# A change to a kernel

A Trainium2 kernel in raw Bass. Each change is traced through the code before it is run; then its result is given, and at the end why.

## The inputs

From the reference program:

~~~python
D_MODEL = 1024
BATCH = 1
SEQ = 256
DEPTH = 2
N_MEM = 256
HEAD_DIM = 64
MEM_HEADS = 4
MEM_WIDTH = MEM_HEADS * HEAD_DIM
MAIN_WIDTH = D_MODEL - MEM_WIDTH
GLA_HEADS = 4
GLA_DV = MAIN_WIDTH // GLA_HEADS
GLA_DK = GLA_DV // 2
GLA_LOWRANK = 16
GLA_TAU = 16.0
GLA_CHUNK = 64
SWA_HEADS = MAIN_WIDTH // HEAD_DIM
SWA_KV_HEADS = 4
WINDOW = 128
ROPE_DIM = HEAD_DIM // 4
ROPE_THETA = 500000.0
D_FF = 2816
N_EXPERTS = 8
TOP_K = 2
D_FF_EXPERT = 3584
EPS = 1e-6
N_LAYERS_A = (DEPTH + 1) // 2
N_LAYERS_B = DEPTH // 2
W_IN_A = 2 * GLA_HEADS * GLA_DK + MAIN_WIDTH + GLA_LOWRANK + MAIN_WIDTH + MEM_WIDTH
W_IN_B = SWA_HEADS * HEAD_DIM + 2 * SWA_KV_HEADS * HEAD_DIM + MEM_WIDTH
kernel_name = "hybrid_gla_swa_sink_memxattn_moe"
_drawn_inputs = setup_inputs
def setup_inputs(seed: int = 0) -> dict:
    key = jax.random.key(seed)
    ks = jax.random.split(key, 20)
    f32 = jnp.float32
    def w(k, shape, fan_in):
        return jax.random.normal(k, shape, f32) * (fan_in ** -0.5)
    def gain(k, shape):
        return 1.0 + 0.05 * jax.random.normal(k, shape, f32)
    x = jax.random.normal(ks[0], (BATCH, SEQ, D_MODEL), f32)
    mem = jax.random.normal(ks[1], (BATCH, N_MEM, D_MODEL), f32)
    offsets = jax.random.randint(ks[2], (BATCH, 1), 0, 4096, dtype=jnp.int32)
    positions = offsets + jnp.arange(SEQ, dtype=jnp.int32)[None, :]
    return {
        "x": x,
        "mem": mem,
        "positions": positions,
        "mix_norm": gain(ks[3], (DEPTH, D_MODEL)),
        "w_in_a": w(ks[4], (N_LAYERS_A, D_MODEL, W_IN_A), D_MODEL),
        "gla_gate_w": w(ks[5], (N_LAYERS_A, GLA_LOWRANK, GLA_HEADS * GLA_DK), GLA_LOWRANK),
        "gla_gate_b": 2.0 + 0.1 * jax.random.normal(ks[6], (N_LAYERS_A, GLA_HEADS * GLA_DK), f32),
        "gla_out_norm": gain(ks[7], (N_LAYERS_A, GLA_DV)),
        "w_in_b": w(ks[8], (N_LAYERS_B, D_MODEL, W_IN_B), D_MODEL),
        "swa_sinks": 0.5 * jax.random.normal(ks[9], (N_LAYERS_B, SWA_HEADS), f32),
        "mem_norm": gain(ks[10], (DEPTH, D_MODEL)),
        "w_mem_kv": w(ks[11], (DEPTH, D_MODEL, 2 * MEM_WIDTH), D_MODEL),
        "w_out": w(ks[12], (DEPTH, D_MODEL, D_MODEL), D_MODEL),
        "ffn_norm": gain(ks[13], (DEPTH, D_MODEL)),
        "ffn_w_gate_up": w(ks[14], (N_LAYERS_A, D_MODEL, 2 * D_FF), D_MODEL),
        "ffn_w_down": w(ks[15], (N_LAYERS_A, D_FF, D_MODEL), D_FF),
        "router_w": w(ks[16], (N_LAYERS_B, D_MODEL, N_EXPERTS), D_MODEL),
        "exp_w_gate_up": w(ks[17], (N_LAYERS_B, N_EXPERTS, D_MODEL, 2 * D_FF_EXPERT), D_MODEL),
        "exp_w_down": w(ks[18], (N_LAYERS_B, N_EXPERTS, D_FF_EXPERT, D_MODEL), D_FF_EXPERT),
        "final_norm": gain(ks[19], (D_MODEL,)),
    }
def setup_inputs(seed=0):
    import zlib
    import numpy as np
    out = dict(_drawn_inputs(seed))
    spreads = {}
    factors = {'swa_sinks': 4.684, 'mem_norm': 4.273}
    for name, (base, spread) in spreads.items():
        noise = np.random.default_rng([zlib.crc32(name.encode()), seed]).standard_normal(out[name].shape)
        drawn = base * np.exp(spread * noise) if base else spread * noise
        out[name] = __import__('jax').numpy.asarray(drawn.astype(out[name].dtype))
    for name, factor in factors.items():
        out[name] = (out[name] * factor).astype(out[name].dtype)
    return out
~~~

## The kernel

This version passes the check below. Parts that the changes do not touch are left out, as marked.

~~~python
import math
from contextlib import ExitStack
import numpy as np
import concourse.bass as bass
import concourse.mybir as mybir
F32 = mybir.dt.float32
F32R = mybir.dt.float32r
I32 = mybir.dt.int32
U32 = mybir.dt.uint32
ALU = mybir.AluOpType
ACT = mybir.ActivationFunctionType
AX = mybir.AxisListType
P = 128
D = 1024
KT = D // P
TOK = 256
TB = TOK // P
HD = 64
MEM_W = 256
MAIN_W = D - MEM_W
GH, GDV, GDK, LOWRANK = 4, 192, 96, 16
GQK = GH * GDK
GLA_TAU, GLA_CHUNK = 16.0, 64
WINDOW = 128
SH, SKV = 12, 4
# ... lines 26 to 30 left out
NE, F_EXP = 8, 3584
E_STEP = 512
E_STEPS = F_EXP // E_STEP
ROUNDS = TOK // P
EPS = 1e-6
MASKED = -1e30
RAW, SPLIT = 3, 6
UNIT = 2048
A_V, A_GLR, A_R, A_QM = 2 * GQK, 2 * GQK + MAIN_W, 2 * GQK + MAIN_W + LOWRANK, 2 * GQK + 2 * MAIN_W + LOWRANK
# ... lines 40 to 45 left out
U_EXP = U_OUT1 + 4
E_UNITS = 6 * E_STEPS
OUT_PAIRS = [3, 0, 1, 2]
Q_PAIRS = [(0, 3), (1, 4), (2, 5), (6, 9), (7, 10), (8, 11)]
def build(nc, x_in, mem_in, positions, mix_norm, w_in_a, gla_gate_w, gla_gate_b, gla_out_norm, w_in_b,
# ... lines 51 to 53 left out
    with ctx:
        place = [16512]
        def sb_at(name, shape, dt, offset):
            return nc.alloc_sbuf_tensor_at(name, shape, dt, offset=offset)
        def sb(name, shape, dt=F32):
            offset = place[0]
            place[0] += (int(np.prod(shape[1:])) * 4 + 31) // 32 * 32
            return sb_at(name, shape, dt, offset)
        def sem(name):
            return ctx.enter_context(nc.semaphore(name))
# ... lines 64 to 67 left out
        hT_at = place[0]
        hT = [sb("hT_hi", [P, KT, TOK], F32R), sb("hT_lo", [P, KT, TOK], F32R)]
# ... lines 70 to 74 left out
        ident = sb("ident", [P, P])
        cum_m = sb("cum_matrix", [P, P])
        rem_m = sb("rem_matrix", [P, P])
        causal = sb("causal_chunks", [P, P])
        before = sb("before_matrix", [P, P])
# ... lines 80 to 86 stand in the diff
        route = sb_at("route", [P, 256], F32, gate_w_at)
        gla_gain = sb("gla_gain", [P, GDV])
# ... lines 89 to 92 left out
        stats = sb("stats", [P, 64])
        rope_c = sb("rope_c", [P, 8, TB * ROPE_HALF])
        swa = sb("swa_stats", [P, 4, TB * SH])
        small = sb("small", [P, 64])
        route_u = sb("route_u", [P, TB, 8], U32)
        rounds_i = sb("rounds_i", [1, 1], I32)
        E0 = place[0]
        xn = sb_at("xn", [P, TB, D], F32, E0)
        z = sb_at("gla_z", [P, TB, A_QM], F32, E0)
        E1 = E0 + TB * A_QM * 4
        memn = sb_at("memn", [P, TB, D], F32, E1)
# ... lines 104 to 108 left out
        abs_g = sb_at("gla_abs_gate", [P, TB, GQK], F32, mT_at)
        ln_g = sb_at("gla_ln_gate", [P, TB, GQK], F32, mT_at + 3072)
        state = [sb_at(f"gla_state{i}", [GDK, GH, GDV], F32, mT_at + a) for i, a in enumerate((0, 3072, 8192))]
        mp = sb_at("mem_probs", [P, TB, 2, 2, TOK], F32, hT_at)
        mpT = sb_at("mem_probsT", [P, 2, 2, TB, TOK], F32, hT_at + 8192)
        squares = sb_at("gla_squares", [P, GDV], F32, hT_at + 8192)
        qdT = sb_at("gla_qT", [GDK, TB, GH, P], F32, hT_at)
        kdT = sb_at("gla_kT", [GDK, TB, GH, P], F32, hT_at + 4096)
        f_silu = [sb_at(f"ffn_silu{i}", [P, 2 * TOK], F32, E0 + 8192 + i * 2048) for i in range(2)]
        f_act = [sb_at(f"ffn_act{i}", [P, 2 * TOK], F32, E0 + 12288 + i * 2048) for i in range(2)]
        f_aT = [[sb_at(f"ffn_aT{i}_{h}", [P, 2, TOK], F32R, E0 + 16384 + i * 4096 + h * 2048) for h in range(2)]
                for i in range(2)]
        qk = sb_at("swa_qk", [P, TB, SH + SKV, HD], F32, E0)
        v_sb = vm[0]
        S = sb_at("swa_scores", [P, SH, 3 * P], F32, E0 + 8192)
# ... lines 124 to 140 stand in the diff
        out_written = sem("out_written")
        weights_landed = [sem(f"weights_landed{i}") for i in range(RAW)]
        weights_hi, weights_lo, weights_used = sem("weights_hi"), sem("weights_lo"), sem("weights_used")
        consts = sem("consts")
# ... lines 145 to 150 stand in the diff
        kv_act, kv_dve = sem("kv_act"), sem("kv_dve")
# ... lines 152 to 159 left out
        gdec, gturn, gturned = sem("gla_decayed"), sem("gla_qk_turned"), sem("gla_qkT_ready")
# ... lines 161 to 167 stand in the diff
        f_hi, f_lo = sem("ffn_aT_hi"), sem("ffn_aT_lo")
# ... lines 169 to 173 left out
        sout = sem("swa_out")
# ... lines 175 to 181 stand in the diff
        e_turned, e_hi, e_lo = sem("expert_turned"), sem("expert_aT_hi"), sem("expert_aT_lo")
        e_y_hi, e_y_lo = sem("expert_y_hi"), sem("expert_y_lo")
        scattered, x_added = sem("scattered"), sem("x_added")
# ... lines 185 to 204 left out
        def qk_pieces(t, half, b):
            src = b[:].rearrange("p (h d) -> p h d", d=HD)
# ... lines 207 to 212 left out
        def _(sp):
# ... lines 214 to 231 left out
                load(n + 2, U_FFN + 4, rows[j - 1])
# ... lines 233 to 244 stand in the diff
                            src = exp_w_gate_up[0, e, k0 * P:(k0 + 4) * P, cols]
                            load(n + i, slot_n + i, src.rearrange("(k p) c -> p k c", p=P))
                    gate_up(base, U_EXP, 0)
                    with sp.Fori(1, E_STEPS) as j:
                        n = sp.snap(base + j * 6 - 2)
                        gate_up(n, U_EXP + 4, j)
                        load(n + 4, U_EXP + 8, down[e, j - 1, 0])
# ... lines 252 to 257 stand in the diff
        @block.gpsimd
        def _(pool):
            count = [0]
            def then(ins):
                count[0] += 1
                ins.then_inc(pool_chain, 1)
                pool.wait_ge(pool_chain, count[0])
# ... lines 265 to 293 left out
            select(window[:, P:2 * P], ALU.is_ge, MASKED, -1, -1, 1)
# ... lines 295 to 302 stand in the diff
            tr = nc.tensor.transpose
            def passes(psum, st, mv, first, last):
# ... lines 305 to 310 left out
            def to_T(src, call, waits):
# ... lines 312 to 600 left out
            mm(bank[4][:, 0:NE], ones[:], mask[1], start=False, stop=True).then_inc(ranks, 1)
            def expert_gate_up(i, n, m):
                for h in range(2):
                    u = unit(n + 2 * i + h, 4, E_STEP, m)
                    for k in range(4):
                        ins = passes(bank[i][:], [a[:, 4 * h + k, 0:P] for a in hT], [a[:, k, :] for a in u],
                                     h == 0 and k == 0, h == 1 and k == 3)
                    ins.then_inc(weights_used, 1)
            def expert_turn():
# ... lines 610 to 672 stand in the diff
            fed = [0]
            def split(n, m=0, words=UNIT):
                act.wait_ge(weights_landed[n % RAW], m * 32 + 16 * (n // RAW + 1))
                if not isinstance(m, int) or n >= SPLIT:
                    act.wait_ge(weights_used, m * 6 + (n - SPLIT + 1))
                A(whi[n % SPLIT][:, 0:words], raw[n % RAW][:, 0:words], ACT.Copy).then_inc(weights_hi, 1)
            def feed(count):
                for _ in range(count):
                    split(fed[0], 0, size(fed[0]))
                    fed[0] += 1
            chain = [0]
            def then(ins):
# ... lines 685 to 698 stand in the diff
                    for i in range(2):
                        k = 2 * b + i
                        ins = A(dst[:, k, :], bank[4 + b][:, i * TOK:(i + 1) * TOK], ACT.Copy,
                                scale=gains[:, gain_col + k:gain_col + k + 1])
                    ins.then_inc(turned_hi, 1)
            def chunk_out(dst, b, last_unit, s=proj_act):
                act.wait_ge(weights_used, last_unit + 1)
                A(dst, b, ACT.Copy).then_inc(s, 1)
            def qk_out(half, b, last_unit):
                act.wait_ge(weights_used, last_unit + 1)
# ... lines 709 to 711 left out
            def mem_attention(l):
                for t in range(TB):
                    act.wait_ge(mmax, 2 * l + t + 1)
                    for par in range(2):
                        for i in range(2):
                            c = 4 * t + 2 * par + i
                            ins = A(mp[:, t, par, i, :], bank[1 + 2 * t + par][:, i * TOK:(i + 1) * TOK], ACT.Exp,
                                    bias=small[:, 8 + c:9 + c], scale=HD ** -0.5,
                                    accum_out=small[:, 16 + c:17 + c])
                            ins.then_inc(mprob, 1)
                for t in range(TB):
                    for par in range(2):
                        act.wait_ge(mturn, 4 * l + 2 * t + par + 1)
                        src = bank[(5, 6, 7, 0)[2 * t + par]][:].rearrange("p (i m s) -> p i m s", i=2, m=2)
# ... lines 726 to 729 left out
                A(mT[0][:, 6:8, :].rearrange("p a b -> p (a b)"), bank[1][:], ACT.Copy).then_inc(mout_hi, 1)
            def main_hi(b, waits):
                waits()
                A(mT[0][:, 2 * b:2 * b + 2, :].rearrange("p a b -> p (a b)"), bank[4 + b][:],
                  ACT.Copy).then_inc(mainT_hi, 1)
            def y_out(b0, last_unit):
                act.wait_ge(weights_used, last_unit + 1)
                for h in range(2):
# ... lines 738 to 747 stand in the diff
            feed(2)
            act.wait_ge(weights_used, U_KV0 + 2)
# ... lines 750 to 790 left out
            for t in range(TB):
                A(z[:, t, A_R:A_QM], z[:, t, A_R:A_QM], ACT.Silu).then_inc(silu_r, 1)
            for i in range(4):
                act.wait_ge(gturn, i + 1)
                dst = (qdT, kdT)[i % 2]
                A(dst[:, i // 2].rearrange("p h s -> p (h s)"), bank[2 + i][0:GDK, :], ACT.Copy).then_inc(gturned, 1)
            for t in range(TB):
                act.wait_ge(go, t + 1)
                for b in range(2):
                    o = o_sb[:, t, 2 * b:2 * b + 2, :]
# ... lines 801 to 817 stand in the diff
                if done is not None:
                    act.wait_ge(f_act_ready, done)
                A(f_silu[par][:], bank[2 * par][:], ACT.Silu).then_inc(f_silu_ready, 1)
            def ffn_hi(par, steps_done):
                act.wait_ge(f_act_ready, steps_done + 1)
                A(f_aT[par][0][:].rearrange("p a b -> p (a b)"), f_act[par][:], ACT.Copy).then_inc(f_hi, 1)
# ... lines 824 to 837 left out
            assert fed[0] == U_B0 - 1 + SPLIT
            feed(1)
# ... lines 840 to 846 stand in the diff
            A(rope_c[:, 2], rope_c[:, 2], ACT.Sin).then_inc(sincos, 1)
            feed(2)
# ... lines 849 to 860 left out
            for t in range(TB):
                for h in range(SH):
                    s = S[:, h, 0:P] if t == 0 else S[:, h, P:3 * P]
                    A(s, s, ACT.Exp, bias=swa[:, 1, t * SH + h:t * SH + h + 1],
                      accum_out=swa[:, 2, t * SH + h:t * SH + h + 1]).then_inc(sprob, 1)
# ... lines 866 to 868 left out
            for h in range(0, SH, 2):
# ... lines 870 to 872 left out
                A(spT[h % 4][:], bank[2][:, 0:3 * P], ACT.Copy).then_inc(spturned_a, 1)
# ... lines 874 to 877 left out
            y_out(0, U_OUT1 + 3)
# ... lines 879 to 936 stand in the diff
            MUL, ADD, SUB = ALU.mult, ALU.add, ALU.subtract
            fed = [0]
            def split(n, m=0, words=UNIT):
                dve.wait_ge(weights_hi, m * 6 + (n + 1))
                V.tensor_tensor(wlo[n % SPLIT][:, 0:words], raw[n % RAW][:, 0:words],
                                whi[n % SPLIT][:, 0:words].bitcast(F32), SUB).then_inc(weights_lo, 1)
            def feed(count):
                for _ in range(count):
                    split(fed[0], 0, size(fed[0]))
                    fed[0] += 1
            chain = [0]
            def then(ins):
                chain[0] += 1
                ins.then_inc(dve_chain, 1)
# ... lines 951 to 957 stand in the diff
            def turned_lo_of(dst, call, gain_col):
# ... lines 959 to 1074 left out
            for t in range(TB):
                dve.wait_ge(silu_r, t + 1)
                r = z[:, t, A_R:A_QM].rearrange("p (h v) -> p h v", h=GH)
                ins = V.tensor_tensor(r, r, gla_gain[:].unsqueeze(1).broadcast_to([P, GH, GDV]), MUL)
                then(ins)
# ... lines 1080 to 1086 stand in the diff
                                                 z[:, t, A_R + h * GDV:A_R + (h + 1) * GDV], MUL, MUL)
                ins.then_inc(onorm, 1)
            for b in range(3):
                main_lo(b, 0)
            feed(4)
            y_out(0, U_OUT0 + 3)
            V.sem_inc(f_act_ready, 1)
            normalise(xn, x, 4, 3)
            turned_lo_of(hT, 3, 32)
            def ffn_act(par, up_unit, m, done):
                dve.wait_ge(weights_used, m * 6 + (up_unit + 1))
# ... lines 1098 to 1178 left out
            for t in range(TB):
# ... lines 1180 to 1184 left out
                V.tensor_tensor(s, s, den.unsqueeze(2).broadcast_to([P, SH, P * (t + 1)]), MUL).then_inc(snorm, 1)
# ... lines 1186 to 1191 left out
                    main_lo(h // 4 - 1, 1)
# ... lines 1193 to 1206 stand in the diff
            then(ins)
# ... lines 1208 to 1214 left out
            V.tensor_tensor(route[:, 32:34].unsqueeze(2), top[:, :, 1:2], top[:, :, 0:1], SUB).then_inc(gap_ready, 1)
# ... lines 1216 to 1244 left out
            for t in range(TB):
                for r in range(ROUNDS):
                    c = 96 + 16 * t + NE * r
                    ins = V.scalar_tensor_tensor(route[:, c:c + 8], bank[2 + t][:, 0:NE], 1.0 - P * r,
                                                 route[:, 64 + NE * t:72 + NE * t], ADD, MUL)
            then(ins)
# ... lines 1251 to 1312 stand in the diff
            ins.then_inc(normed, 1)
# ... lines 1314 to 1331 left out
~~~

## The check

Each version is built for the chip and then run in the instruction-level simulator with its race detector on. The run must end, and the outputs must be finite and agree with the reference within bounds. A version can fail by a data race, a semaphore race, a deadlock, NaN or inf, wrong values, a read of memory that it has not written, or a refusal by the build. The simulator fills memory that was never written with NaN and refuses most reads of bytes that still belong to an earlier tile. The race detector takes semaphore waits and drains, with what follows from them, as order. Queue order serves between TensorE's matmuls and transposes, except in the row-tile case below; on another engine it does not order a compute instruction's write after an earlier compute instruction's read, whatever the distance. It also counts as data races, when nothing orders them, two engines on one PSUM bank and 32-partition quadrant, reads included; two matmuls from different row tiles of one tiling mode into one bank and quadrant; and two Pool instructions in which different Q7 cores both read or both write the same 16 partitions, the cores being counted from each operand's start partition. A wait on an engine's compute instruction covers its earlier compute instructions. Most reads of SBUF or PSUM bytes last written under another tensor's name are refused, padding included.

## Change 1, to the kernel above

~~~diff
--- before.py
+++ after.py
@@ -80,7 +80,6 @@
         ones = sb("ones", [P, P])
         window = sb("window_mask", [P, 3 * P])
         iota = sb("iota", [P, P])
-        zeros = sb("zeros", [P, P], F32R)
         gains = sb("gains", [P, 48])
         gate_w_at = place[0]
         gate_w = sb("gate_w", [LOWRANK + 1, GQK])
@@ -124,17 +123,16 @@
         rope = [sb_at(f"rope{i}", [P, TB, SH + SKV, ROPE_HALF], F32, E0 + 8192 + i * 1024) for i in range(4)]
         qkT = sb_at("swa_qkT", [P, KT, TOK], F32, hT_at)
         spT = [sb_at(f"swa_probsT{i}", [P, 3 * P], F32, E0 + i * 1536) for i in range(4)]
-        xs = [sb_at("xn_hi", [P, TB, D], F32R, E0 + 8192), sb_at("xn_lo", [P, TB, D], F32R, E0 + 16384)]
-        pick = sb_at("pick", [P, TB, P], F32R, E0)
-        pickT = sb_at("pickT", [P, TOK], F32R, E0 + 1024)
-        e_silu = sb_at("expert_silu", [P, E_STEP], F32, E0 + 2048)
-        e_act = sb_at("expert_act", [P, E_STEP], F32, E0 + 4096)
+        pick = sb_at("pick", [P, TB, P], F32, E0 + 8192)
+        pickT = sb_at("pickT", [P, TOK], F32R, E0 + 9216)
+        e_silu = sb_at("expert_silu", [P, E_STEP], F32, E0 + 10240)
+        e_act = sb_at("expert_act", [P, E_STEP], F32, E0 + 12288)
         e_aT = [hT[h][:, 0:4, P:TOK] for h in range(2)]
         y_s = [mT[h][:, 0:4, :].rearrange("p a b -> p (a b)") for h in range(2)]
         final_gain = sb_at("final_gain", [P, D], F32, mT_at + 8192 + 4096)
-        out_sb = sb_at("out_sb", [P, TB, D], F32, E0 + 8192)
+        out_sb = sb_at("out_sb", [P, TB, D], F32, E0 + 14336)
         assert E1 + 9216 <= 229368, E0
-        o_sb = sb_at("gla_o", [P, TB, A_QM], F32, E0)[:, :, 0:MAIN_W].rearrange("p t (h v) -> p t h v", h=GH)
+        o_sb = z[:, :, 0:MAIN_W].rearrange("p t (h v) -> p t h v", h=GH)
         bank = [ctx.enter_context(nc.psum_tensor(f"bank{i}", [P, 512], F32)) for i in range(8)]
         x_loaded, mem_loaded, params_loaded = sem("x_loaded"), sem("mem_loaded"), sem("params_loaded")
         final_gain_loaded = sem("final_gain_loaded")
@@ -145,6 +143,7 @@
         pool_chain, act_chain, dve_chain = sem("pool_chain"), sem("act_chain"), sem("dve_chain")
         gains_turned, gains_ready = sem("gains_turned"), sem("gains_ready")
         root_ready = sem("root_ready")
+        squares_ready = sem("squares_ready")
         normed = sem("normed")
         turned = sem("turned")
         turned_hi, turned_lo = sem("turned_hi"), sem("turned_lo")
@@ -161,7 +160,7 @@
         gattn, gattn_ready = sem("gla_attn_done"), sem("gla_attn_ready")
         gkv, gstate = sem("gla_kv"), sem("gla_state")
         go, go_act, go_dve = sem("gla_o_done"), sem("gla_o_act"), sem("gla_o_dve")
-        silu_r, oroot, onorm = sem("silu_r"), sem("gla_o_root"), sem("gla_o_normed")
+        silu_r, osquares, oroot, onorm = sem("silu_r"), sem("gla_o_squares"), sem("gla_o_root"), sem("gla_o_normed")
         mainT, mainT_hi, mainT_lo = sem("mainT"), sem("mainT_hi"), sem("mainT_lo")
         y_act, y_dve = sem("y_act"), sem("y_dve")
         f_silu_ready, f_act_ready = sem("ffn_silu_ready"), sem("ffn_act_ready")
@@ -175,7 +174,6 @@
         router_hi, router_lo, logits = sem("router_hi"), sem("router_lo"), sem("logits")
         gap_ready, gap_exp = sem("gap_ready"), sem("gap_exp")
         mask_ready, ranks, routed = sem("mask_ready"), sem("ranks"), sem("routed")
-        xs_hi, xs_lo = sem("xs_hi"), sem("xs_lo")
         pick_made, pick_turned, pickT_ready = sem("pick_made"), sem("pick_turned"), sem("pickT_ready")
         gathered, gath_hi, gath_lo = sem("gathered"), sem("gathered_hi"), sem("gathered_lo")
         e_silu_ready, e_act_ready = sem("expert_silu"), sem("expert_act")
@@ -233,12 +231,10 @@
             load(U_B0 - 1, U_B0 - 1, wdn[F_DENSE - F_STEP:F_DENSE, :].rearrange("(k p) c -> p k c", p=P))
             for i, src in enumerate(tail):
                 load(U_B0 + i, U_B0 + i, src)
-            sp.wait_ge(routed, 1)
-            rounds = sp.value_load(rounds_i[0:1, 0:1], min_val=1, max_val=ROUNDS)
             down = exp_w_down[0].rearrange("e (j u k p) c -> e j u p k c", u=2, k=2, p=P)
-            with sp.Fori(0, rounds) as r:
+            def load_experts(r):
                 with sp.Fori(0, NE) as e:
-                    base = sp.snap(r * (NE * E_UNITS) + e * E_UNITS + U_EXP)
+                    base = sp.snap(e * E_UNITS + (r * NE * E_UNITS + U_EXP))
                     def gate_up(n, slot_n, j):
                         for i, (c0, k0) in enumerate(((0, 0), (0, 4), (F_EXP, 0), (F_EXP, 4))):
                             cols = bass.ds(j * E_STEP + c0, E_STEP)
@@ -252,6 +248,11 @@
                         load(n + 5, U_EXP + 9, down[e, j - 1, 1])
                     load(base + (E_UNITS - 2), U_EXP + E_UNITS - 2, down[e, E_STEPS - 1, 0])
                     load(base + (E_UNITS - 1), U_EXP + E_UNITS - 1, down[e, E_STEPS - 1, 1])
+            load_experts(0)
+            sp.wait_ge(routed, 1)
+            rounds = sp.value_load(rounds_i[0:1, 0:1], min_val=1, max_val=ROUNDS)
+            with sp.If(rounds > 1):
+                load_experts(1)
             sp.wait_ge(normed, 6)
             sp.dma_start(out[0].rearrange("(t p) d -> p t d", p=P), out_sb[:]).then_inc(out_written, 16)
             sp.wait_ge(out_written, 16)
@@ -295,8 +296,17 @@
             select(window[:, 2 * P:3 * P], ALU.is_ge, MASKED, 0, 1, -1)
             then(pool.iota(iota[:], pattern=[[1, P]], base=0, channel_multiplier=0,
                            allow_small_or_imprecise_dtypes=True))
-            then(pool.memset(zeros[:].bitcast(F32), 0.0))
             pool.memset(ones[:], 1.0).then_inc(consts, 1)
+            def inverse_root(sums, n, ready):
+                then(pool.tensor_scalar(sums, sums, 1.0 / n, EPS, ALU.mult, ALU.add))
+                pool.tensor_scalar(sums, sums, -0.5, None, ALU.pow).then_inc(ready, 1)
+            for i in range(6):
+                pool.wait_ge(squares_ready, TB * (i + 1))
+                inverse_root(stats[:, 2 * i:2 * i + 2], D, root_ready)
+                if i == 1:
+                    for t in range(TB):
+                        pool.wait_ge(osquares, GH * (t + 1))
+                        inverse_root(small[:, 40 + 4 * t:44 + 4 * t], GDV, oroot)
         @block.tensor
         def _(pe):
             mm = nc.tensor.matmul
@@ -610,63 +620,68 @@
                 for i in range(4):
                     ins = tr(bank[2][:, i * P:(i + 1) * P], e_act[:, i * P:(i + 1) * P], ident[:])
                 ins.then_inc(e_turned, 1)
-            def expert_down(n, m, last):
+            def expert_down(n, m, first, last):
                 for i in range(2):
                     u = unit(n + i, 2, D, m)
                     for k in range(2):
                         for h in range(2):
                             ins = passes(bank[3 + h][:], [a[:, 2 * i + k, :] for a in e_aT],
-                                         [a[:, k, h * 512:(h + 1) * 512] for a in u], False,
-                                         last and i == 1 and k == 1)
+                                         [a[:, k, h * 512:(h + 1) * 512] for a in u],
+                                         first and i == 0 and k == 0, last and i == 1 and k == 1)
                     ins.then_inc(weights_used, 1)
-            pe.wait_ge(xs_lo, 1)
+            def gather(count):
+                pe.wait_ge(pick_made, count)
+                for k in range(KT):
+                    for b in range(TB):
+                        ins = mm(bank[6 + k // 4][:, k % 4 * P:(k % 4 + 1) * P], xn[:, b, k * P:(k + 1) * P],
+                                 pick[:, b, :], start=(b == 0), stop=(b == 1))
+                    if k % 4 == 3:
+                        ins.then_inc(gathered, 1)
+            def first_gate(count, n, m):
+                pe.wait_ge(gath_lo, count * 2)
+                expert_gate_up(0, n, m)
+            def middle_step(s, m, first):
+                pe.wait_ge(e_silu_ready, s)
+                expert_gate_up(0, U_EXP + 4, m)
+                pe.wait_ge(e_act_ready, s)
+                expert_turn()
+                expert_gate_up(1, U_EXP + 4, m)
+                pe.wait_ge(e_lo, s)
+                expert_down(U_EXP + 8, m, first, False)
+            gather(1)
+            first_gate(1, U_EXP, 0)
             pe.wait_ge(routed, 1)
             rounds = pe.value_load(rounds_i[0:1, 0:1], min_val=1, max_val=ROUNDS)
-            with pe.Fori(0, rounds) as r:
-                with pe.Fori(0, NE) as e:
-                    t = pe.snap(r * NE + e)
-                    steps = pe.snap(t * E_STEPS)
-                    pe.wait_ge(pick_made, t + 1)
+            total = pe.snap(rounds * NE)
+            with pe.Fori(0, total) as t:
+                steps = pe.snap(t * E_STEPS)
+                expert_gate_up(1, U_EXP, steps)
+                pe.wait_ge(x_added, t * 4 + 1)
+                for b in range(TB):
+                    ins = tr(bank[2][:, b * P:(b + 1) * P], pick[:, b, :], ident[:])
+                ins.then_inc(pick_turned, 1)
+                pe.wait_ge(pickT_ready, t + 1)
+                middle_step(pe.snap(steps + 1), steps, True)
+                with pe.Fori(2, E_STEPS - 1) as j:
+                    middle_step(pe.snap(steps + j), pe.snap(steps + (j - 1)), False)
+                middle_step(pe.snap(steps + (E_STEPS - 1)), pe.snap(steps + (E_STEPS - 2)), False)
+                pe.wait_ge(e_act_ready, steps + E_STEPS)
+                expert_turn()
+                with pe.If(total > t + 1):
+                    gather(t + 2)
+                pe.wait_ge(e_lo, steps + E_STEPS)
+                expert_down(U_EXP + E_UNITS - 2, steps, False, True)
+                with pe.If(total > t + 1):
+                    first_gate(t + 2, U_EXP + E_UNITS, steps)
+                for h in range(2):
+                    pe.wait_ge(e_y_lo, t * 2 + (h + 1))
                     for b in range(TB):
-                        ins = tr(bank[2][:, b * P:(b + 1) * P], pick[:, b, :].bitcast(F32), ident[:])
-                    ins.then_inc(pick_turned, 1)
-                    for k in range(KT):
-                        for b in range(TB):
-                            for i in range(2):
-                                ins = mm(bank[6 + k // 4][:, k % 4 * P:(k % 4 + 1) * P],
-                                         xs[i][:, b, k * P:(k + 1) * P], pick[:, b, :],
-                                         start=(b == 0 and i == 0), stop=(b == 1 and i == 1))
-                        if k % 4 == 3:
-                            ins.then_inc(gathered, 1)
-                    for h in range(2):
-                        mm(bank[3 + h][:], zeros[:], xs[0][:, 0, 0:512], start=True, stop=False)
-                    pe.wait_ge(gath_lo, t * 2 + 2)
-                    expert_gate_up(0, U_EXP, steps)
-                    expert_gate_up(1, U_EXP, steps)
-                    with pe.Fori(1, E_STEPS) as j:
-                        s = pe.snap(steps + j)
-                        m = pe.snap(steps + (j - 1))
-                        pe.wait_ge(e_silu_ready, s)
-                        expert_gate_up(0, U_EXP + 4, m)
-                        pe.wait_ge(e_act_ready, s)
-                        expert_turn()
-                        expert_gate_up(1, U_EXP + 4, m)
-                        pe.wait_ge(e_lo, s)
-                        expert_down(U_EXP + 8, m, False)
-                    pe.wait_ge(e_act_ready, steps + E_STEPS)
-                    expert_turn()
-                    pe.wait_ge(e_lo, steps + E_STEPS)
-                    expert_down(U_EXP + E_UNITS - 2, steps, True)
-                    pe.wait_ge(pickT_ready, t + 1)
-                    for h in range(2):
-                        pe.wait_ge(e_y_lo, t * 2 + (h + 1))
-                        for b in range(TB):
-                            o = bank[(0, 1, 6, 7)[2 * h + b]]
-                            mm(o[:], pickT[:, b * P:(b + 1) * P], y_s[0][:, h * 512:(h + 1) * 512],
-                               start=True, stop=False)
-                            ins = mm(o[:], pickT[:, b * P:(b + 1) * P], y_s[1][:, h * 512:(h + 1) * 512],
-                                     start=False, stop=True)
-                            ins.then_inc(scattered, 1)
+                        o = bank[(6, 7, 5, 2)[2 * h + b]]
+                        mm(o[:], pickT[:, b * P:(b + 1) * P], y_s[0][:, h * 512:(h + 1) * 512],
+                           start=True, stop=False)
+                        ins = mm(o[:], pickT[:, b * P:(b + 1) * P], y_s[1][:, h * 512:(h + 1) * 512],
+                                 start=False, stop=True)
+                        ins.then_inc(scattered, 1)
         @block.scalar
         def _(act):
             A = nc.scalar.activation
@@ -685,14 +700,10 @@
                 chain[0] += 1
                 ins.then_inc(act_chain, 1)
                 act.wait_ge(act_chain, chain[0])
-            def root_mean_square(src, junk, col):
+            def sum_squares(src, junk, col):
                 for t in range(TB):
                     A(junk[:, t, :], src[:, t, :], ACT.Square,
-                      accum_out=stats[:, col + t:col + t + 1]).then_inc(act_chain, 1)
-                chain[0] += 2
-                act.wait_ge(act_chain, chain[0])
-                A(stats[:, col:col + 2], stats[:, col:col + 2], ACT.Sqrt, bias=EPS,
-                  scale=1.0 / D).then_inc(root_ready, 1)
+                      accum_out=stats[:, col + t:col + t + 1]).then_inc(squares_ready, 1)
             def turned_hi_of(dst, call, gain_col):
                 for b in range(4):
                     act.wait_ge(turned, 4 * call + b + 1)
@@ -738,10 +749,10 @@
                     A(x[:, 0, h * 512:(h + 1) * 512], bank[b0 + h][:], ACT.Copy).then_inc(y_act, 1)
             act.wait_ge(consts, 1)
             act.wait_ge(mem_loaded, 16)
-            root_mean_square(memn, xn, 0)
+            sum_squares(memn, xn, 0)
             feed(1)
             act.wait_ge(x_loaded, 16)
-            root_mean_square(x, xn, 2)
+            sum_squares(x, xn, 2)
             feed(5)
             act.wait_ge(gains_ready, 1)
             turned_hi_of(mT[0], 0, 16)
@@ -801,17 +812,14 @@
                     then(A(o, bank[2 * t + b][:, 0:2 * GDV].rearrange("p (h v) -> p h v", h=2), ACT.Copy))
                     for h in range(2):
                         c = 40 + 4 * t + 2 * b + h
-                        ins = A(squares[:], o[:, h, :], ACT.Square, accum_out=small[:, c:c + 1])
-                        then(ins)
-                A(small[:, 40 + 4 * t:44 + 4 * t], small[:, 40 + 4 * t:44 + 4 * t], ACT.Sqrt, bias=EPS,
-                  scale=1.0 / GDV).then_inc(oroot, 1)
+                        A(squares[:], o[:, h, :], ACT.Square, accum_out=small[:, c:c + 1]).then_inc(osquares, 1)
             for b in range(3):
                 main_hi(b, lambda: act.wait_ge(mainT, b + 1))
             feed(4)
             y_out(0, U_OUT0 + 3)
             act.wait_ge(y_act, 2)
             act.wait_ge(y_dve, 2)
-            root_mean_square(x, xn, 4)
+            sum_squares(x, xn, 4)
             turned_hi_of(hT[0], 3, 32)
             def ffn_silu(par, last_unit, m, done):
                 act.wait_ge(weights_used, m * 6 + (last_unit + 1))
@@ -840,7 +848,7 @@
             y_out(4, U_B0 - 1)
             act.wait_ge(y_act, 4)
             act.wait_ge(y_dve, 4)
-            root_mean_square(x, xn, 6)
+            sum_squares(x, xn, 6)
             turned_hi_of(hT[0], 4, 8)
             act.wait_ge(angles, 1)
             A(rope_c[:, 1], rope_c[:, 0], ACT.Sin).then_inc(sincos, 1)
@@ -879,58 +887,68 @@
             act.dma_start(final_gain[:], final_norm.partition_broadcast(P)).then_inc(final_gain_loaded, 16)
             act.wait_ge(y_act, 6)
             act.wait_ge(y_dve, 6)
-            root_mean_square(x, xn, 8)
+            sum_squares(x, xn, 8)
+            feed(2)
             turned_hi_of(hT[0], 5, 40)
             act.wait_ge(params_loaded, 16 * 9)
             A(router[0][:].rearrange("p k e -> p (k e)"), router_raw[:].rearrange("p k e -> p (k e)"),
               ACT.Copy).then_inc(router_hi, 1)
-            for t in range(TB):
-                ins = A(xs[0][:, t, :], xn[:, t, :], ACT.Copy)
-            ins.then_inc(xs_hi, 1)
+            feed(2)
             act.wait_ge(gap_ready, 1)
             A(route[:, 32:34], route[:, 32:34], ACT.Exp).then_inc(gap_exp, 1)
+            feed(2)
+            assert fed[0] == U_EXP + SPLIT
+            def gathered_hi(count):
+                for b in range(2):
+                    act.wait_ge(gathered, count * 2 + (b - 1))
+                    for k in range(4):
+                        ins = A(hT[0][:, 4 * b + k, 0:P], bank[6 + b][:, k * P:(k + 1) * P], ACT.Copy,
+                                scale=gains[:, 40 + 4 * b + k:41 + 4 * b + k])
+                    ins.then_inc(gath_hi, 1)
+            def down_hi(s):
+                act.wait_ge(e_turned, s)
+                A(e_aT[0], bank[2][:].rearrange("p (a b) -> p a b", a=4), ACT.Copy).then_inc(e_hi, 1)
+            def middle_step(m, s, splits):
+                for i in range(2):
+                    split(U_EXP + 10 + i, m)
+                down_hi(s)
+                act.wait_ge(weights_used, m * 6 + (U_EXP + 6))
+                act.wait_ge(e_act_ready, s)
+                A(e_silu[:], bank[0][:], ACT.Silu).then_inc(e_silu_ready, 1)
+                for i in range(2, splits):
+                    split(U_EXP + 10 + i, m)
+            gathered_hi(1)
             act.wait_ge(routed, 1)
             rounds = act.value_load(rounds_i[0:1, 0:1], min_val=1, max_val=ROUNDS)
-            with act.Fori(0, rounds) as r:
-                with act.Fori(0, NE) as e:
-                    t = act.snap(r * NE + e)
-                    steps = act.snap(t * E_STEPS)
-                    act.wait_ge(pick_turned, t + 1)
-                    A(pickT[:], bank[2][:, 0:TOK], ACT.Copy).then_inc(pickT_ready, 1)
-                    for b in range(2):
-                        act.wait_ge(gathered, t * 2 + (b + 1))
-                        for k in range(4):
-                            ins = A(hT[0][:, 4 * b + k, 0:P], bank[6 + b][:, k * P:(k + 1) * P], ACT.Copy,
-                                    scale=gains[:, 40 + 4 * b + k:41 + 4 * b + k])
-                        ins.then_inc(gath_hi, 1)
-                    for i in range(SPLIT):
-                        split(U_EXP + i, steps)
-                    for i in range(2):
-                        split(U_EXP + SPLIT + i, steps)
-                    act.wait_ge(weights_used, steps * 6 + (U_EXP + 2))
-                    A(e_silu[:], bank[0][:], ACT.Silu).then_inc(e_silu_ready, 1)
-                    for i in range(2, 4):
-                        split(U_EXP + SPLIT + i, steps)
-                    def step(m, s, splits):
-                        for i in range(2):
-                            split(U_EXP + 10 + i, m)
-                        act.wait_ge(e_turned, s)
-                        A(e_aT[0], bank[2][:].rearrange("p (a b) -> p a b", a=4), ACT.Copy).then_inc(e_hi, 1)
-                        act.wait_ge(weights_used, m * 6 + (U_EXP + 6))
-                        act.wait_ge(e_act_ready, s)
-                        A(e_silu[:], bank[0][:], ACT.Silu).then_inc(e_silu_ready, 1)
-                        for i in range(2, splits):
-                            split(U_EXP + 10 + i, m)
-                    with act.Fori(1, E_STEPS - 1) as j:
-                        step(act.snap(steps + (j - 1)), act.snap(steps + j), 6)
-                    step(act.snap(steps + (E_STEPS - 2)), act.snap(steps + (E_STEPS - 1)), 2)
-                    act.wait_ge(e_turned, steps + E_STEPS)
-                    A(e_aT[0], bank[2][:].rearrange("p (a b) -> p a b", a=4), ACT.Copy).then_inc(e_hi, 1)
-                    act.wait_ge(weights_used, steps * 6 + (U_EXP + E_UNITS))
-                    for h in range(2):
-                        A(y_s[0][:, h * 512:(h + 1) * 512], bank[3 + h][:], ACT.Copy).then_inc(e_y_hi, 1)
-            act.wait_ge(x_added, rounds * (NE * 4))
-            root_mean_square(x, xn, 10)
+            total = act.snap(rounds * NE)
+            with act.Fori(0, total) as t:
+                steps = act.snap(t * E_STEPS)
+                for i in range(2):
+                    split(U_EXP + SPLIT + i, steps)
+                A(e_silu[:], bank[0][:], ACT.Silu).then_inc(e_silu_ready, 1)
+                act.wait_ge(pick_turned, t + 1)
+                A(pickT[:], bank[2][:, 0:TOK], ACT.Copy).then_inc(pickT_ready, 1)
+                for i in range(2, 4):
+                    split(U_EXP + SPLIT + i, steps)
+                with act.Fori(1, E_STEPS - 1) as j:
+                    middle_step(act.snap(steps + (j - 1)), act.snap(steps + j), 6)
+                middle_step(act.snap(steps + (E_STEPS - 2)), act.snap(steps + (E_STEPS - 1)), 2)
+                with act.If(total > t + 1):
+                    split(U_EXP + E_UNITS, steps)
+                    split(U_EXP + E_UNITS + 1, steps)
+                down_hi(steps + E_STEPS)
+                with act.If(total > t + 1):
+                    split(U_EXP + E_UNITS + 2, steps)
+                    gathered_hi(t + 2)
+                    split(U_EXP + E_UNITS + 3, steps)
+                act.wait_ge(weights_used, steps * 6 + (U_EXP + E_UNITS))
+                for h in range(2):
+                    A(y_s[0][:, h * 512:(h + 1) * 512], bank[3 + h][:], ACT.Copy).then_inc(e_y_hi, 1)
+                with act.If(total > t + 1):
+                    split(U_EXP + E_UNITS + 4, steps)
+                    split(U_EXP + E_UNITS + 5, steps)
+            act.wait_ge(x_added, rounds * (NE * 4) + 1)
+            sum_squares(x, xn, 10)
         @block.vector
         def _(dve):
             V = nc.vector
@@ -951,7 +969,6 @@
                 dve.wait_ge(dve_chain, chain[0])
             def normalise(dst, src, col, count):
                 dve.wait_ge(root_ready, count)
-                then(V.reciprocal(stats[:, col:col + 2], stats[:, col:col + 2]))
                 for t in range(TB):
                     ins = V.tensor_scalar(dst[:, t, :], src[:, t, :], stats[:, col + t:col + t + 1], None, MUL)
                 ins.then_inc(normed, 1)
@@ -1080,7 +1097,6 @@
             for t in range(TB):
                 dve.wait_ge(oroot, t + 1)
                 c = 40 + 4 * t
-                then(V.reciprocal(small[:, c:c + 4], small[:, c:c + 4]))
                 for h in range(GH):
                     o = o_sb[:, t, h, :]
                     ins = V.scalar_tensor_tensor(o, o, small[:, c + h:c + h + 1],
@@ -1193,14 +1209,12 @@
             main_lo(2, 1)
             y_out(0, U_OUT1 + 3)
             normalise(xn, x, 8, 5)
+            feed(2)
             turned_lo_of(hT, 5, 40)
             dve.wait_ge(router_hi, 1)
             V.tensor_tensor(router[1][:].rearrange("p k e -> p (k e)"), router_raw[:].rearrange("p k e -> p (k e)"),
                             router[0][:].bitcast(F32).rearrange("p k e -> p (k e)"), SUB).then_inc(router_lo, 1)
-            dve.wait_ge(xs_hi, 1)
-            for t in range(TB):
-                ins = V.tensor_tensor(xs[1][:, t, :], xn[:, t, :], xs[0][:, t, :].bitcast(F32), SUB)
-            ins.then_inc(xs_lo, 1)
+            feed(2)
             dve.wait_ge(logits, 1)
             for t in range(TB):
                 ins = V.tensor_copy(route[:, NE * t:NE * (t + 1)], bank[t][:, 0:NE])
@@ -1251,62 +1265,84 @@
             then(V.tensor_scalar(route[:, 96:128], route[:, 96:128], 1.0, None, SUB))
             then(V.tensor_reduce(route[0:1, 38:39], bank[4][0:1, 0:NE], AX.X, ALU.max))
             V.tensor_scalar(rounds_i[:], route[0:1, 38:39], float(P), 1.0, ALU.is_gt, ADD).then_inc(routed, 1)
+            def make_pick(t):
+                for b in range(TB):
+                    c = t + (96 + 16 * b)
+                    slot = route[:, c:c + 1] if isinstance(t, int) else route[:, bass.ds(c, 1)]
+                    ins = V.tensor_scalar(pick[:, b, :], iota[:], slot, None, ALU.is_equal)
+                ins.then_inc(pick_made, 1)
+            def gathered_lo(count):
+                for b in range(2):
+                    dve.wait_ge(gath_hi, count * 2 + (b - 1))
+                    for k in range(4):
+                        ins = V.scalar_tensor_tensor(
+                            hT[1][:, 4 * b + k, 0:P], bank[6 + b][:, k * P:(k + 1) * P],
+                            gains[:, 40 + 4 * b + k:41 + 4 * b + k], hT[0][:, 4 * b + k, 0:P].bitcast(F32),
+                            MUL, SUB)
+                    ins.then_inc(gath_lo, 1)
+            def activate(s, up_unit, m):
+                dve.wait_ge(weights_used, m * 6 + (up_unit + 1))
+                dve.wait_ge(e_silu_ready, s)
+                V.tensor_tensor(e_act[:], e_silu[:], bank[1][:], MUL).then_inc(e_act_ready, 1)
+            def down_lo(s):
+                dve.wait_ge(e_hi, s)
+                V.tensor_tensor(e_aT[1], bank[2][:].rearrange("p (a b) -> p a b", a=4),
+                                e_aT[0].bitcast(F32), SUB).then_inc(e_lo, 1)
+            V.sem_inc(x_added, 1)
             dve.wait_ge(routed, 1)
+            make_pick(0)
+            feed(2)
+            assert fed[0] == U_EXP + SPLIT
+            gathered_lo(1)
             rounds = dve.value_load(rounds_i[0:1, 0:1], min_val=1, max_val=ROUNDS)
-            with dve.Fori(0, rounds) as r:
-                with dve.Fori(0, NE) as e:
-                    t = dve.snap(r * NE + e)
-                    steps = dve.snap(t * E_STEPS)
+            total = dve.snap(rounds * NE)
+            with dve.Fori(0, total) as t:
+                steps = dve.snap(t * E_STEPS)
+                for i in range(2):
+                    split(U_EXP + SPLIT + i, steps)
+                activate(steps + 1, U_EXP + 3, steps)
+                for i in range(2, 4):
+                    split(U_EXP + SPLIT + i, steps)
+                with dve.Fori(1, E_STEPS - 1) as j:
+                    m, s = dve.snap(steps + (j - 1)), dve.snap(steps + j)
+                    for i in range(2):
+                        split(U_EXP + 10 + i, m)
+                    down_lo(s)
+                    for i in range(2, 4):
+                        split(U_EXP + 10 + i, m)
+                    activate(s + 1, U_EXP + 7, m)
+                    for i in range(4, 6):
+                        split(U_EXP + 10 + i, m)
+                m, s = dve.snap(steps + (E_STEPS - 2)), dve.snap(steps + (E_STEPS - 1))
+                for i in range(2):
+                    split(U_EXP + 10 + i, m)
+                down_lo(s)
+                with dve.If(total > t + 1):
+                    make_pick(t + 1)
+                    split(U_EXP + E_UNITS, steps)
+                    split(U_EXP + E_UNITS + 1, steps)
+                activate(s + 1, U_EXP + 7, m)
+                down_lo(steps + E_STEPS)
+                with dve.If(total > t + 1):
+                    split(U_EXP + E_UNITS + 2, steps)
+                    gathered_lo(t + 2)
+                    split(U_EXP + E_UNITS + 3, steps)
+                for h in range(2):
+                    dve.wait_ge(e_y_hi, t * 2 + (h + 1))
+                    V.tensor_tensor(y_s[1][:, h * 512:(h + 1) * 512], bank[3 + h][:],
+                                    y_s[0][:, h * 512:(h + 1) * 512].bitcast(F32), SUB).then_inc(e_y_lo, 1)
+                with dve.If(total > t + 1):
+                    split(U_EXP + E_UNITS + 4, steps)
+                    split(U_EXP + E_UNITS + 5, steps)
+                for h in range(2):
                     for b in range(TB):
-                        ins = V.tensor_scalar(pick[:, b, :], iota[:], route[:, bass.ds(t + (96 + 16 * b), 1)], None,
-                                              ALU.is_equal)
-                    ins.then_inc(pick_made, 1)
-                    for b in range(2):
-                        dve.wait_ge(gath_hi, t * 2 + (b + 1))
-                        for k in range(4):
-                            ins = V.scalar_tensor_tensor(
-                                hT[1][:, 4 * b + k, 0:P], bank[6 + b][:, k * P:(k + 1) * P],
-                                gains[:, 40 + 4 * b + k:41 + 4 * b + k], hT[0][:, 4 * b + k, 0:P].bitcast(F32),
-                                MUL, SUB)
-                        ins.then_inc(gath_lo, 1)
-                    for i in range(SPLIT + 4):
-                        split(U_EXP + i, steps)
-                    def activate(s, up_unit, m):
-                        dve.wait_ge(weights_used, m * 6 + (up_unit + 1))
-                        dve.wait_ge(e_silu_ready, s)
-                        V.tensor_tensor(e_act[:], e_silu[:], bank[1][:], MUL).then_inc(e_act_ready, 1)
-                    def down_lo(s):
-                        dve.wait_ge(e_hi, s)
-                        V.tensor_tensor(e_aT[1], bank[2][:].rearrange("p (a b) -> p a b", a=4),
-                                        e_aT[0].bitcast(F32), SUB).then_inc(e_lo, 1)
-                    def step(m, s, splits):
-                        for i in range(2):
-                            split(U_EXP + 10 + i, m)
-                        down_lo(s)
-                        for i in range(2, min(splits, 4)):
-                            split(U_EXP + 10 + i, m)
-                        activate(s + 1, U_EXP + 7, m)
-                        for i in range(4, splits):
-                            split(U_EXP + 10 + i, m)
-                    activate(steps + 1, U_EXP + 3, steps)
-                    with dve.Fori(1, E_STEPS - 1) as j:
-                        step(dve.snap(steps + (j - 1)), dve.snap(steps + j), 6)
-                    step(dve.snap(steps + (E_STEPS - 2)), dve.snap(steps + (E_STEPS - 1)), 2)
-                    down_lo(steps + E_STEPS)
-                    for h in range(2):
-                        dve.wait_ge(e_y_hi, t * 2 + (h + 1))
-                        V.tensor_tensor(y_s[1][:, h * 512:(h + 1) * 512], bank[3 + h][:],
-                                        y_s[0][:, h * 512:(h + 1) * 512].bitcast(F32), SUB).then_inc(e_y_lo, 1)
-                    for h in range(2):
-                        for b in range(TB):
-                            dve.wait_ge(scattered, t * 4 + (2 * h + b + 1))
-                            xo = x[:, b, h * 512:(h + 1) * 512]
-                            V.scalar_tensor_tensor(xo, bank[(0, 1, 6, 7)[2 * h + b]][:],
-                                                   route[:, bass.ds(t + (128 + 16 * b), 1)], xo,
-                                                   MUL, ADD).then_inc(x_added, 1)
+                        dve.wait_ge(scattered, t * 4 + (2 * h + b + 1))
+                        xo = x[:, b, h * 512:(h + 1) * 512]
+                        V.scalar_tensor_tensor(xo, bank[(6, 7, 5, 2)[2 * h + b]][:],
+                                               route[:, bass.ds(t + (128 + 16 * b), 1)], xo,
+                                               MUL, ADD).then_inc(x_added, 1)
             dve.wait_ge(root_ready, 6)
             dve.wait_ge(final_gain_loaded, 16)
-            then(V.reciprocal(stats[:, 10:12], stats[:, 10:12]))
             for t in range(TB):
                 ins = V.scalar_tensor_tensor(out_sb[:, t, :], x[:, t, :], stats[:, 10 + t:11 + t], final_gain[:],
                                              MUL, MUL)
~~~

### Trace

1. Hunks in order.
- `zeros` is removed.
- `xs` is removed. `pick` (now F32) is at E0+8192, `pickT` E0+9216, `e_silu` E0+10240, `e_act` E0+12288, `out_sb` E0+14336. `o_sb` becomes a view of `z`.
- Semaphores: `squares_ready` and `osquares` come, `xs_hi` and `xs_lo` go.
- SP: `load_experts(0)` runs before `routed`; round 1 sits under `sp.If`.
- Pool: `inverse_root` (mult/add, then pow) replaces ACT Sqrt plus DVE reciprocal.
- PE: fp32 `gather`, one loop of `total`, gather and first gate of t+1 inside trip t, scatter banks 6, 7, 5, 2.
- ACT: `sum_squares` without waits, six early feeds, reordered loop.
- DVE: matching feeds, `make_pick`, reordered loop, `V.sem_inc(x_added, 1)`.

2. Layout. `xn` takes E0..E0+8192. `pick` 1024 bytes ends at 9216, `pickT` at 10240, `e_silu` at 12288, `e_act` at 14336, `out_sb` at 22528. The old `xs_lo` reached 24576 in the same phase, so the end is no further out. `xn` is no longer overlapped by `pick`, which matters because the gather reads it until the last trip. Each new name is written first: `pick` by DVE, `pickT` and `e_silu` by ACT, `e_act` and `out_sb` by DVE. The older tenants at E0+8192 are attention and FFN data, finished before `normalise(xn, x, 8, 5)`.

3. `o_sb`. The old tensor was `[P, TB, A_QM]` at E0, and `z` has that shape and offset. The bytes are identical; only the name changes. `z[:, t, A_R:...]` starts at column 1552, past MAIN_W=768. Nothing new is overwritten.

4. Pool roots. Squares add 2 to `squares_ready` per call; Pool waits 2, 4, 6, 8, 10, 12 on columns 0, 2, ..., 10. That matches the ACT calls. Between i=1 and i=2 it waits `osquares` 4 and 8; ACT increments once for each of four heads per t. Pool's printed stream ends here, so nothing waits behind these. The first op goes through `then`, so pow reads finished data. All operands are SBUF and start at partition 0, each core staying on its own partitions. The value is (sum/n+EPS)^-0.5, which is what sqrt and reciprocal gave; both reciprocals and the one before the output are removed. Whether pow is taken on Pool: the Trainium skill does not say.

5. Do the removed ACT waits expose anything? `o` is still copied under `then` before Square reads it. DVE's in-place write of `o` follows `oroot`, which follows the squares. The two Squares for h=0 and h=1 write `squares[:]` back to back with no wait, and `sum_squares(memn, xn, 0)` and `sum_squares(x, xn, 2)` both write `xn`. These are write-after-write on one engine into scratch that nobody reads. The Trainium skill calls ScalarE strict FIFO, and the check names a write after an earlier read as the unordered case. No reader sees either order, so no value depends on it; a detector report remains the residual doubt. DVE's `xn` write follows `root_ready` 2, hence all four Squares.

6. Early feeds. U_EXP = U_OUT1+4. Units U_EXP..U_EXP+5 need `weights_used` up to U_EXP, which `y_out(0, U_OUT1 + 3)` already awaited. With three raw slots, unit +3 needs low part +0. ACT feeds 0,1; DVE feeds 0,1 after `normalise`; ACT feeds 2,3 after `router_hi`; DVE feeds 2,3 before `logits`; ACT feeds 4,5 after `gap_ready`; DVE feeds them after `make_pick(0)`. No wait points backwards. The `load` and `size` bodies are left out.

7. First trip, PE. `gather(1)` waits `pick_made` 1, so route is finished and DVE's reads of banks 0 to 3 are over. Both operands are F32, 128 columns, into 6 and 7. `gathered` reaches 1 after bank 6 and 2 after bank 7; ACT waits count*2+(b-1) = 1, 2. DVE reads bank 6 after ACT's `gath_hi` while ACT reads bank 7. `first_gate` waits `gath_lo` 2, then uses units 0,1 into bank 0. In the loop units 2,3 go to bank 1; `x_added` 1 comes from `sem_inc`; the pick transposes go to bank 2; PE waits `pickT_ready` 1 before any turn rewrites bank 2.

8. First trip, ACT and DVE. ACT splits 6,7 need `weights_used` U_EXP+1 and +2, so bank 0 is complete for Silu. Splits 8,9 need units 2,3. DVE splits 6,7, then `activate(1, U_EXP+3, 0)` after unit 3. PE `middle_step(1, 0, True)` uses 4,5, turns, uses 6,7, then downs 8,9 with start on the first pass of each of banks 3 and 4. That replaces the zeros matmul that opened those banks.

9. Middle trip, j=3: m=steps+2, s=steps+3. ACT splits 22,23 after units 16,17, does `down_hi(3)`, then Silu, then 24 to 27. DVE splits 22,23, `down_lo(3)`, 24,25, `activate(4)`, 26,27. DVE's 24 waits on ACT's 24, which comes after Silu; Silu needs only `e_act_ready` 3 and used units, both earlier. No cycle.

10. End of a trip with t+1 < total. The last middle step splits 40,41. ACT splits 42,43 after units 36,37; their raw slots need low 39 and 40, both done. DVE does `make_pick(t+1)`: a write over `pick` that PE read for gather and transposes. It stands after `down_lo(steps+6)`, which follows `e_turned`, later than both reads on PE. `activate(steps+7)` lets PE turn and gather. Banks 6,7 are free because this trip waited `x_added` 4t+1. Unit 44 needs low 41, unit 45 low 42. PE downs 40,41, then `first_gate` waits `gath_lo` 2(t+2) and uses 42,43.

11. Could scatter overwrite a gather not yet evacuated? It writes 6,7 after `first_gate`'s `gath_lo`. Bank 2 is free after `e_lo`, bank 5 otherwise unused in the loop. Banks 3,4 are read by ACT after unit 41 and by DVE after `e_y_hi`; the next start there follows both `e_y_lo` waits. `hT[0][:, :, 0:P]` is rewritten after `gathered`, later on PE than gate units 36,37. Splits 46,47 need units 40,41 and low 43, 44. ACT and DVE agree.

12. Last trip: all the `If`s are skipped on t+1 = total on each engine alike, so `pick_made` and `gathered` balance. SP loads 8*42 units per round, as PE uses. ACT waits `x_added` rounds*32+1, matching 1+4*total; only then is `xn` scratch again, after every gather. `normed` reaches 6 as before.

13. Weighing. The riskiest new access is the overlapped gather into banks 6 and 7 before scatter, closed by `pe.wait_ge(gath_lo, count * 2)`. Remaining doubts are the same-engine scratch rewrites of step 5, as a possible race, and pow on Pool, as a possible refusal. No fault is established, so the forecast is a pass.

Verdict before the run: it passes the check (chance of passing: 69 in 100).

### Result

The version was refused by the build.

~~~text
AssertionError: tensor_scalar on nc.gpsimd: op0=pow and op1=bypass must each be one of bypass, add, subtract, mult, max, min, is_equal, is_gt, is_ge, is_le, is_lt, the Pool engine's TENSOR_SCALAR op set (neuron-cc: NCC_IXCG966 "Instruction engine check failed (Pool)"; a bit-vector op pair is a Vector-engine-only form there, NCC_IBIR766). not_equal and the bit-vector ops run on nc.vector.tensor_scalar; divide, pow, mod and abs_max on neither engine's tensor_scalar
  line 1365, in kernel: build(nc, *args, res)
  line 259, in build: @block.gpsimd
  line 305, in _: inverse_root(stats[:, 2 * i:2 * i + 2], D, root_ready)
  line 302, in inverse_root: pool.tensor_scalar(sums, sums, -0.5, None, ALU.pow).then_inc(ready, 1)
~~~

## Trying a fix

The build refuses the second `pool.tensor_scalar` of `inverse_root`. In the message, op0=pow is that line's `ALU.pow`, op1=bypass is its missing second operation, and line 305 is the call for `stats`; the build stops at its first call. The earlier mult/add pair is in the listed set. Step 10 of the trace does not bear on this, and step 4 left it open. The change set it off by moving the roots to Pool. The call for `small` has the same slip. The message bars pow on `nc.vector.tensor_scalar` too, so moving the line to DVE is no cure. A repair must supply both steps of the inverse root: ScalarE's `Sqrt`, ordered after its squares, and DVE's `reciprocal`, at all three consumers. Both forms ran in the passing kernel, and `squares_ready` and `osquares` supply the counts.

~~~diff
--- before.py
+++ after.py
@@ -298,14 +298,4 @@
                            allow_small_or_imprecise_dtypes=True))
             pool.memset(ones[:], 1.0).then_inc(consts, 1)
-            def inverse_root(sums, n, ready):
-                then(pool.tensor_scalar(sums, sums, 1.0 / n, EPS, ALU.mult, ALU.add))
-                pool.tensor_scalar(sums, sums, -0.5, None, ALU.pow).then_inc(ready, 1)
-            for i in range(6):
-                pool.wait_ge(squares_ready, TB * (i + 1))
-                inverse_root(stats[:, 2 * i:2 * i + 2], D, root_ready)
-                if i == 1:
-                    for t in range(TB):
-                        pool.wait_ge(osquares, GH * (t + 1))
-                        inverse_root(small[:, 40 + 4 * t:44 + 4 * t], GDV, oroot)
         @block.tensor
         def _(pe):
@@ -705,4 +695,7 @@
                     A(junk[:, t, :], src[:, t, :], ACT.Square,
                       accum_out=stats[:, col + t:col + t + 1]).then_inc(squares_ready, 1)
+                act.wait_ge(squares_ready, col + TB)
+                A(stats[:, col:col + 2], stats[:, col:col + 2], ACT.Sqrt, bias=EPS,
+                  scale=1.0 / D).then_inc(root_ready, 1)
             def turned_hi_of(dst, call, gain_col):
                 for b in range(4):
@@ -814,4 +807,7 @@
                         c = 40 + 4 * t + 2 * b + h
                         A(squares[:], o[:, h, :], ACT.Square, accum_out=small[:, c:c + 1]).then_inc(osquares, 1)
+                        act.wait_ge(osquares, c - 39)
+                A(small[:, 40 + 4 * t:44 + 4 * t], small[:, 40 + 4 * t:44 + 4 * t], ACT.Sqrt, bias=EPS,
+                  scale=1.0 / GDV).then_inc(oroot, 1)
             for b in range(3):
                 main_hi(b, lambda: act.wait_ge(mainT, b + 1))
@@ -970,4 +966,5 @@
             def normalise(dst, src, col, count):
                 dve.wait_ge(root_ready, count)
+                then(V.reciprocal(stats[:, col:col + 2], stats[:, col:col + 2]))
                 for t in range(TB):
                     ins = V.tensor_scalar(dst[:, t, :], src[:, t, :], stats[:, col + t:col + t + 1], None, MUL)
@@ -1098,4 +1095,5 @@
                 dve.wait_ge(oroot, t + 1)
                 c = 40 + 4 * t
+                then(V.reciprocal(small[:, c:c + 4], small[:, c:c + 4]))
                 for h in range(GH):
                     o = o_sb[:, t, h, :]
@@ -1344,4 +1342,5 @@
             dve.wait_ge(root_ready, 6)
             dve.wait_ge(final_gain_loaded, 16)
+            then(V.reciprocal(stats[:, 10:12], stats[:, 10:12]))
             for t in range(TB):
                 ins = V.scalar_tensor_tensor(out_sb[:, t, :], x[:, t, :], stats[:, 10 + t:11 + t], final_gain[:],
~~~

No pow is left. `squares_ready` reaches `col + TB` after each call, and `c - 39` runs from 1 to 8, so each `Sqrt` follows its sums. `root_ready` still reaches 6 and `oroot` 2. The waits also order the rewrites of `squares` and `xn`. The main risk is a fault in the reordered expert loop that the refusal hid, since that loop has never run. A pass is more likely than not. Chance of passing: 73 in 100.

The patched version passed the check.

The pass confirms that the build refused only the pow, and that the reordered expert loop holds in the simulator; nothing was run on a chip. The patch cures the fault but gives up the roots on Pool. "A repair must supply" ScalarE's `Sqrt` is too strong: another route to the inverse root is not excluded. `Sqrt` needs only the fourth `osquares` count of each `t`; no run tested the earlier waits' removal.

## Why change 1 failed

The rule comes from the message: each op of a `tensor_scalar` on `nc.gpsimd` must be in Pool's own short set, and an op outside it is refused when the instruction is built, whatever its operands, waits and counts. Before the change ScalarE's `Sqrt` and VectorE's `reciprocal` formed the same value, so no power op was needed.

On a chip. The build refuses this version, so no program exists and nothing reaches a chip.

The trace in hindsight. Step 4 went wrong by leaving the op open. It checked the counts, the memory and the partitions of the Pool roots, but "Whether pow is taken on Pool" stayed unanswered, and step 13 still ended in a pass with "pow on Pool, as a possible refusal" only a remaining doubt. The printed code gave a warning: the kernel that passed used `ACT.Sqrt` and `V.reciprocal`, and none of its printed lines uses `ALU.pow`, so nothing printed there vouched for that op on any engine. The exact list of allowed ops is not printed before the message.

Step 5 left a race on `squares[:]` and `xn` as a doubt. The patched version waits for `osquares` after each Square of a head and for `squares_ready` at the end of each `sum_squares` call, so the later rewrites are ordered. Its pass therefore does not settle that doubt: no run shown here tests the rewrites without a wait.

To carry over. When a change moves arithmetic to another engine or brings in an ALU op absent from the passing lines, check that op against that engine's op set for that instruction; on Pool, `tensor_scalar` takes no `pow`, and per the message VectorE's does not either.
